# A change to a kernel

A Trainium2 kernel in raw Bass. Each change is traced through the code before it is run; then its result is given, and at the end why.

## The inputs

From the reference program:

~~~python
D_MODEL = 2048
BATCH = 1
SEQ = 256
DEPTH = 1
N_MIXERS = 2
N_META = 16
CONV_WIDTH = 31
HEAD_DIM = 64
N_HEADS = D_MODEL // HEAD_DIM
N_KV_HEADS = N_HEADS // 8
GROUP = N_HEADS // N_KV_HEADS
WINDOW = 128
BLOCK = 128
N_BUCKETS = 32
MAX_DISTANCE = 128
D_FF = ((8 * D_MODEL + 3 * 256 - 1) // (3 * 256)) * 256
QKV_WIDTH = (N_HEADS + 2 * N_KV_HEADS) * HEAD_DIM
RMS_EPS = 1e-6
LN_EPS = 1e-5
NEG_INF = -1e30
CHUNK = 64
FOX_HEADS = 8
FOX_HEAD_DIM = 128
FOX_WIDTH = FOX_HEADS * FOX_HEAD_DIM
Q_BLOCK = 128
FORGET_BIAS_INIT = 3.0
POOL_WINDOWS = (2, 4, 8, 16)
POOL_GROUPS = len(POOL_WINDOWS)
POOL_WIDTH = 1024
POOL_GROUP_DIM = POOL_WIDTH // POOL_GROUPS
N_BRANCHES = 2
IN_SPLITS = (
    FOX_WIDTH,
    2 * FOX_WIDTH,
    3 * FOX_WIDTH,
    3 * FOX_WIDTH + FOX_HEADS,
    3 * FOX_WIDTH + FOX_HEADS + POOL_WIDTH,
)
IN_COLS = 3 * FOX_WIDTH + FOX_HEADS + POOL_WIDTH + N_BRANCHES * D_MODEL
PEER_HEADS = 8
PEER_KEYS = 128
PEER_EXPERTS = PEER_KEYS * PEER_KEYS
def setup_inputs(seed=0):
    out = dict(first_inputs(seed))
    for name, value in second_inputs(seed + 1).items():
        if name != "x":
            out[name + "_2"] = value
    return out
def setup_inputs(seed=0):
    import zlib
    import numpy as np
    out = dict(_drawn_inputs(seed))
    spreads = {}
    factors = {'norm_ffn_post': 3.568,
     'norm1_g_2': 5.072,
     'q_norm_g_2': 8.0,
     'k_norm_g_2': 22.011,
     'pool_scale_2': 17.574,
     'norm2_g_2': 30.344}
    for name, (base, spread) in spreads.items():
        noise = np.random.default_rng([zlib.crc32(name.encode()), seed]).standard_normal(out[name].shape)
        drawn = base * np.exp(spread * noise) if base else spread * noise
        out[name] = jnp.asarray(drawn.astype(out[name].dtype))
    for name, factor in factors.items():
        out[name] = (out[name] * factor).astype(out[name].dtype)
    return out
~~~

## The kernel

This version passes the check below. Parts that the changes do not touch are left out, as marked.

~~~python
from contextlib import ExitStack, contextmanager
import numpy as np
import concourse.bass as bass
from concourse import mybir
D = 2048
T, META = 256, 16
TT = T // 128
KT = D // 128
L = META + T
FF = 5632
TAPS = 31
HEADS, HD = 8, 128
# ... lines 13 to 15 left out
PH, TOPK, NKEYS = 8, 16, 128
SLOTS = PH * TOPK
# ... lines 18 to 37 left out
BANKS8 = range(8)
def per_round(**signals):
    full, empty = signals.pop("full", {}), signals.pop("empty", {})
    out = dict(signals)
    out.update({f"full{b}": k for b, k in full.items()})
    out.update({f"empty{b}": k for b, k in empty.items()})
    if "used" in out:
        out["split"] = out["hi"] = out["used"]
        out["quad"] = out["used"] // 4
    return out
def each(banks, k=1):
    return {b: k for b in banks}
PER_ROUND = {
# ... lines 51 to 54 left out
    "ln": per_round(root=1, ln=7, silu=7, silu_hi=4, act=4, full=each((0, 1)), empty=each((0, 1))),
    "w_out": per_round(used=4, full={0: 1}, empty=each((0, 1))),
    "post": per_round(ssq=2, ms=2, root=2, rstd=1, xn=8, res=8, evac=8, full=each(BANKS8), empty=each(BANKS8)),
    "ffn": per_round(used=12, gate=4, hf=4, hhi=4, hlo=4, full={**each((0, 2, 4, 6), 2), **each((1, 3, 5))}, empty=each(BANKS8, 2)),
    "qk": per_round(used=4, full=each((0, 1, 2)), empty=each(range(4))),
    "forget": per_round(z_step=2, z_ln=1, logf=1, full=each((6, 7)), empty=each((6, 7))),
    "head_sums": per_round(qsq=4, root=1, rs=1, full={5: 1}, empty={5: 1}),
    "head_scales": per_round(full=each((6, 7), 4), empty=each((6, 7), 4)),
    "v": per_round(used=4, full={4: 1}, empty=each((4, 5))),
    "cum": per_round(lfb=1, full={6: 1}, empty={6: 1}),
    "score": per_round(full=each(range(4)), empty=each(range(4))),
    "softmax": per_round(negmax=1, exp=1, prob=2),
    "pin": per_round(used=4, full=each((0, 1, 2)), empty=each(range(4))),
# ... lines 68 to 76 stand in the diff
    "query": per_round(used=4, full=each((0, 1, 2)), empty=each(range(4))),
    "keys_4": per_round(full=each((4, 5)), empty=each((4, 5))),
    "keys_6": per_round(full=each((6, 7)), empty=each((6, 7))),
# ... lines 80 to 113 left out
def rooms_of(narrow, wide, start, tiles, first=(), turn=None):
    rooms = []
    turn = turn or range(narrow)
    last, times = {}, [0] * (wide + len(first))
# ... lines 118 to 125 left out
        last[r] = k
# ... lines 127 to 130 left out
    def after(self, key, k):
        base = self.base.get(key, 0)
        assert isinstance(base, int) or self.low.get(key, 0) + k > 0, (key, k)
        return base + k
    @contextmanager
    def rounds(self, engine, stage, times=1, **own):
        per = {**PER_ROUND[stage], **own}
        start, low = dict(self.base), dict(self.low)
        if times == 1:
            yield 0
            start, low = self.base, self.low
        else:
            with engine.Fori(0, times) as i:
                self.base = {**start, **{key: start.get(key, 0) + i * k for key, k in per.items()}}
                yield i
        self.base = {**start, **{key: start.get(key, 0) + times * k for key, k in per.items()}}
        self.low = {**low, **{key: low.get(key, 0) + times * k for key, k in per.items()}}
    def past(self, stage, times=1):
# ... lines 149 to 151 left out
def wait(engine, semaphore, value):
    if not (isinstance(value, int) and value <= 0):
        engine.wait_ge(semaphore, value)
def two_layers(nc, stream, dense_u, taps, columns, x, meta, b_out, g_mix_post, g_ffn, g_ffn_post, g_norm1, g_norm2, w_forget,
               forget_bias, group_w, keys, expert_u, expert_v, out):
    f32, f32r, u32 = mybir.dt.float32, mybir.dt.float32r, mybir.dt.uint32
    ACT, ALU, AX = mybir.ActivationFunctionType, mybir.AluOpType, mybir.AxisListType
    K, Q = 1024, 32
    at = (nc.sbuf_base + 63) // 64 * 64
    names = set()
    def place(name, shape, offset, dt=f32):
        assert name not in names
        names.add(name)
        return nc.alloc_sbuf_tensor_at(name, shape, dt, offset=offset)
# ... lines 166 to 186 left out
    negmax = keep("s_negmax", [128, TT * HEADS])
    den = keep("s_den", [128, TT * HEADS])
# ... lines 189 to 198 left out
    S = at
# ... lines 200 to 211 left out
    sig = place("s_sig", [128, 4, L], S + 6912)
# ... lines 213 to 233 left out
    qk = place("s_qk", [128, 2 * HEADS, T], S + 0)
# ... lines 235 to 242 left out
    row_of = place("s_row_of", [2 * HEADS, 2 * HEADS, 128], S + 33 * K)
    column_of = place("s_column_of", [128, 2 * HEADS, 2 * HEADS], S + 76 * K)
# ... lines 245 to 257 stand in the diff
    xn = place("s_xn", [128, TT, D], S + 0)
    g2_row = place("s_g2_row", [128, D], S + 32 * K)
# ... lines 260 to 264 left out
    NU, NV, NW, NH, BATCH, LAG = 5, 7, 4, 4, 4, 4
    ROUTES, GROUPS = TT * PH, TOPK // BATCH
# ... lines 267 to 324 left out
    with ExitStack() as ctx:
        bank = [ctx.enter_context(nc.psum_tensor(f"bank{b}", [128, 512], f32)) for b in range(8)]
        def sem(name):
            return ctx.enter_context(nc.semaphore(name))
# ... lines 329 to 331 left out
        panel_used = sem("panel_used")
        bank_full = [sem(f"bank_full{b}") for b in range(8)]
        bank_empty = [sem(f"bank_empty{b}") for b in range(8)]
# ... lines 335 to 365 left out
        rs_ready, of_ready = sem("rs_ready"), sem("of_ready")
        lfb_ready = sem("lfb_ready")
# ... lines 368 to 373 stand in the diff
        gates_ready = sem("gates_ready")
        distance_ready = sem("distance_ready")
# ... lines 376 to 393 left out
        def _(sp):
# ... lines 395 to 402 left out
            with sp.Fori(1, NPANELS // 4) as q:
                for s in range(4):
                    sp.wait_ge(panel_used, q * 4 + (s - 4 + 1 + 1))
                    sp.dma_start(raw[s][:, :], panels[bass.ds(q, 1), s].rearrange("a p n -> (a p) n"))\
                        .then_inc(raw_loaded[s], 16)
            for d in range(NE, 2 * DENSE):
                if d == DENSE:
                    sp.wait_ge(panel_used, NPANELS + 1 + DENSE)
# ... lines 411 to 418 left out
                else:
                    sp.wait_ge(panel_used, NPANELS + 1 + d + 1 - 2)
# ... lines 421 to 431 left out
        def _(pool):
# ... lines 433 to 458 left out
            pool.wait_ge(panel_used, 1 + 2)
# ... lines 460 to 464 left out
            pool.wait_ge(panel_used, 1 + 32 + 6)
# ... lines 466 to 484 left out
            for g, w in enumerate(POOL_WINDOWS):
                src, s = pin[:, 2 * g:2 * g + 2, :], 1
                own = src
                for k in range(g + 1):
                    dst = (win_a, win_b)[k % 2][:, :, :]
# ... lines 490 to 510 left out
            def gather_u(k):
# ... lines 512 to 521 left out
                r, _, last = u_room[k]
# ... lines 523 to 533 left out
            def gather_v(k):
# ... lines 535 to 543 left out
                r, _, last = v_room[k]
# ... lines 545 to 559 left out
        def _(act):
# ... lines 561 to 563 left out
            def split_hi(c):
                s = (c + 1) % 4
                act.wait_ge(raw_loaded[s], n.after("quad", (c + 1) // 4 + 1) * 16)
                act.wait_ge(panel_used, n.after("used", c))
                act.activation(w_hi[s % 2][:, :], raw[s][:, :], ACT.Copy).then_inc(hi_ready, 1)
            def chunk_squared(src, junk, t, c, first):
                part = slice(c * 512, (c + 1) * 512)
# ... lines 571 to 582 left out
            def early_root():
                act.activation(stat[:, 10:11], stat[:, 10:11], ACT.Sqrt)
# ... lines 585 to 590 left out
            with n.rounds(act, "norm0"):
# ... lines 592 to 598 left out
                act.activation(meta_junk[:, :], meta_sb[:, :], ACT.Square,
                               accum_out=stat[0:META, 2:3]).then_inc(ssq_ready, 1)
# ... lines 601 to 608 left out
            def gate_sigmoid(i, j):
                act.wait_ge(panel_used, n.after("used", 8 * i + 2 * j + 2))
# ... lines 611 to 617 left out
                act.activation(sig[:, j, :], source, ACT.Sigmoid, bias=col("b_g", 4 * i + j)).then_inc(bank_empty[2 * j + 1], 1)
# ... lines 619 to 628 left out
            def conv_squared(first, last):
                act.wait_ge(conv_ready, last)
                act.activation(sq[:, first:last, :], cvo[:, first:last, :], ACT.Square).then_inc(square_ready, 1)
# ... lines 632 to 673 left out
            with n.rounds(act, "ln"):
                act.wait_ge(bank_empty[1], n.after("empty1", 1))
                act.activation(rstd[:, :], rstd[:, :], ACT.Sqrt, bias=stat[:, 9:10]).then_inc(root_ready, 1)
# ... lines 677 to 702 left out
            def post(base):
                mean_root(1)
                split_hi(0)
# ... lines 706 to 713 left out
                post(4)
            def hidden_hi(blk):
# ... lines 716 to 722 stand in the diff
                        split_hi(c0)
                    if blk:
                        hidden_hi(0)
                    split_hi(c0 + 1)
                    split_hi(c0 + 2)
                    for j in range(2):
                        act.wait_ge(bank_empty[c0 + j], n.after(f"empty{c0 + j}", 1))
                        act.activation(sg[:, j, :], sg[:, j, :], ACT.Silu).then_inc(gate_ready, 1)
# ... lines 731 to 736 stand in the diff
                ffn(True)
# ... lines 738 to 745 stand in the diff
                ins.then_inc(ssq_ready, 1)
            with n.rounds(act, "post"):
                post(12)
            def copies_out(i, dst, offset):
                for j in range(4):
                    if j < 3:
                        act.wait_ge(bank_full[j], n.after(f"full{j}", 1))
                    else:
                        act.wait_ge(panel_used, n.after("used", 4))
                    act.activation(dst[:, bass.ds(i * 4 + j, 1), offset:offset + T].rearrange("p a t -> p (a t)"),
                                   bank[j][:, 0:T], ACT.Copy).then_inc(bank_empty[j], 1)
            def heads_squared(i):
                act.wait_ge(bank_empty[3], n.after("empty3", 0))
                act.activation(qsq[:, 4 * i:4 * i + 4, :], qk[:, 4 * i:4 * i + 4, :], ACT.Square).then_inc(qsq_ready, 1)
            for i in range(4):
                with n.rounds(act, "qk"):
                    for c in range(4):
                        if i or c:
# ... lines 764 to 770 stand in the diff
                    act.wait_ge(bank_full[6], n.after("full6", 1))
                    act.activation(four_z[:, :], bank[6][:, 0:T], ACT.Copy).then_inc(bank_empty[6], 1)
                    split_hi(0)
                    split_hi(1)
# ... lines 775 to 777 left out
                    act.activation(fg[:, 1, :], fg[:, 1, :], ACT.Exp, scale=-1.0).then_inc(z_step, 1)
                    act.wait_ge(z_step, n.after("z_step", 2))
                    act.activation(fg[:, 2, :], fg[:, 1, :], ACT.Ln, bias=1.0).then_inc(z_ln, 1)
            for r in range(2):
                with n.rounds(act, "pin"):
# ... lines 783 to 793 left out
                    copies_out(r, pin, PADP)
            n.past("head_scales")
            for r in range(2):
                with n.rounds(act, "v"):
                    for c in range(4):
                        split_hi(c)
                    for t in range(TT):
                        if t == 0:
                            act.wait_ge(bank_full[4], n.after("full4", 1))
                        else:
                            act.wait_ge(panel_used, n.after("used", 4))
# ... lines 805 to 819 stand in the diff
                    act.wait_ge(bank_full[b], n.after(f"full{b}", half + 1))
# ... lines 821 to 851 stand in the diff
                        for e in range(2):
                            act.wait_ge(bank_full[e], n.after(f"full{e}", 1))
                            act.activation(pts[:, e, :], bank[e][:, 0:384], ACT.Copy).then_inc(bank_empty[e], 1)
                        split_hi(r)
# ... lines 856 to 872 stand in the diff
                act.activation(a_hi[:, 4 * g:4 * g + 4, 0:T], merged[:, 4 * g:4 * g + 4, :], ACT.Copy).then_inc(merged_hi, 1)
# ... lines 874 to 884 stand in the diff
            split_hi(0)
            with n.rounds(act, "merged"):
                act.wait_ge(part_ready, n.after("part", 0))
                merged_split(3)
# ... lines 889 to 953 left out
            def spreads(g):
                act.wait_ge(hid_ready, g + 1)
                if g == 0:
                    act.wait_ge(panel_used, NPANELS + 1 + 1)
                wait(act, v_used, 4 * (g + 1 - NW))
# ... lines 959 to 973 left out
            def dense_hidden(d):
                b = 4 + (d + 2) % 4
                act.wait_ge(panel_used, NPANELS + 1 + d + 1)
# ... lines 977 to 993 left out
            def one_keys(f):
# ... lines 995 to 999 left out
                for e in range(4):
                    token = (4 * f + e) % 128
                    ins = act.activation(four[:, e * NKEYS:(e + 1) * NKEYS], iota_f[:, :], ACT.Abs, scale=-1.0,
                                         bias=slots_t[t][:, SLOTS + token:SLOTS + token + 1])
# ... lines 1004 to 1043 left out
        def _(dve):
# ... lines 1045 to 1055 left out
            def split_lo(c):
                s = (c + 1) % 4
                dve.wait_ge(hi_ready, n.after("hi", c + 1))
                dve.tensor_tensor(w_lo[s % 2][:, :], raw[s][:, :], w_hi[s % 2][:, :].bitcast(f32), ALU.subtract)\
                    .then_inc(split_ready, 1)
# ... lines 1061 to 1240 left out
            for i in range(4):
                with n.rounds(dve, "w_out"):
# ... lines 1243 to 1245 left out
                    for t in range(TT):
                        if t == 0:
                            dve.wait_ge(bank_full[0], n.after("full0", 1))
                        else:
                            dve.wait_ge(panel_used, n.after("used", 4))
                        part = slice(i * 512, (i + 1) * 512)
                        dve.tensor_tensor(yrow[:, t, part], bank[t][:, :], bout_row[:, part], ALU.add).then_inc(bank_empty[t], 1)
# ... lines 1253 to 1255 left out
            def normed_chunk(dst, row, c):
                part = slice(c * 512, (c + 1) * 512)
# ... lines 1258 to 1260 left out
            def post(row, pre_row):
                def gains(t, c):
                    part = slice(c * 512, (c + 1) * 512)
# ... lines 1264 to 1274 left out
                for c in range(4):
                    part = slice(c * 512, (c + 1) * 512)
                    for t in range(TT):
                        dve.scalar_tensor_tensor(xres[:, t, part], gained[:, t, part], stat[:, 4 + t:5 + t], xres[:, t, part],
                                                 ALU.mult, ALU.add).then_inc(res_ready, 1)
# ... lines 1280 to 1293 left out
            def ffn(first, last=False):
                def halves_added(dst, b, used, k):
                    if b % 2:
                        dve.wait_ge(panel_used, n.after("used", used))
                    else:
                        dve.wait_ge(bank_full[b], n.after(f"full{b}", k))
                    dve.tensor_reduce(dst, bank[b][:, :].rearrange("p (h t) -> p t h", h=2), AX.X, ALU.add).then_inc(bank_empty[b], 1)
                def hidden_parts(blk):
                    for j in range(2):
                        f, b = 2 * blk + j, 4 * blk + 2 + j
                        dve.wait_ge(gate_ready, n.after("gate", f + 1))
                        dve.wait_ge(bank_empty[b], n.after(f"empty{b}", 1))
                        dve.tensor_tensor(hf[:, f, :], hf[:, f, :], sg[:, j, :], ALU.mult).then_inc(hf_ready, 1)
                    for f in range(2 * blk, 2 * blk + 2):
                        dve.wait_ge(hhi_ready, n.after("hhi", f + 1))
                        dve.tensor_tensor(h_lo[:, f, :], hf[:, f, :], h_hi[:, f, :].bitcast(f32), ALU.subtract).then_inc(hlo_ready, 1)
                for blk in range(2):
                    c0 = 4 * blk
                    if blk or not first:
                        split_lo(c0)
                    if blk:
                        hidden_parts(0)
                    split_lo(c0 + 1)
                    for j in range(2):
                        halves_added(sg[:, j, :], c0 + j, c0 + 2, 1)
                    split_lo(c0 + 2)
                    split_lo(c0 + 3)
                    for j in range(2):
                        halves_added(hf[:, 2 * blk + j, :], c0 + 2 + j, c0 + 4, 1)
                split_lo(8)
                hidden_parts(1)
                for c in range(9, 11 if last else 12):
                    split_lo(c)
                for b in range(8):
                    t, c = (1, b) if b < 4 else (0, b - 4)
                    if b == 7:
                        dve.wait_ge(panel_used, n.after("used", 12))
                    else:
                        dve.wait_ge(bank_full[b], n.after(f"full{b}", 1 if b % 2 else 2))
                    dst = yrow[:, t, c * 512:(c + 1) * 512]
                    if first:
                        dve.tensor_copy(dst, bank[b][:, :]).then_inc(bank_empty[b], 1)
                    else:
                        dve.tensor_tensor(dst, dst, bank[b][:, :], ALU.add).then_inc(bank_empty[b], 1)
            with n.rounds(dve, "ffn"):
                ffn(True)
            with n.rounds(dve, "ffn", FF // 512 - 2):
                ffn(False)
            with n.rounds(dve, "ffn"):
                ffn(False, True)
            for b in range(8):
                dve.wait_ge(bank_empty[b], n.after(f"empty{b}", 0))
            dve.wait_ge(rows_loaded, 48)
# ... lines 1347 to 1357 stand in the diff
                    dve.wait_ge(small_loaded, 32)
                    dve.wait_ge(bank_full[7], n.after("full7", 1))
                    dve.tensor_tensor(fg[:, 0, :].rearrange("p (t h) -> p t h", t=TT), bank[7][:, 0:TT * HEADS].rearrange("p (t h) -> p t h", t=TT),
                                      fb[:, :].unsqueeze(1).to_broadcast([128, TT, HEADS]), ALU.add).then_inc(bank_empty[7], 1)
                    split_lo(1)
                    dve.wait_ge(z_ln, n.after("z_ln", 1))
                    link(dve.tensor_scalar(fg[:, 3, :], fg[:, 1, :], 1.0, None, ALU.add))
                    step(dve.reciprocal(fg[:, 4, :], fg[:, 3, :]))
                    link(dve.tensor_scalar(fg[:, 5, :], fg[:, 3, :], -1.0, None, ALU.add))
# ... lines 1367 to 1408 left out
            def scores(r):
                with n.rounds(dve, "score"):
                    for e in range(2):
# ... lines 1412 to 1415 left out
                        dve.tensor_scalar(bias_t[:, e, 128:384], bank[e][:, 0:256], -1.0, cq[:, HEADS + h:HEADS + h + 1],
                                          ALU.mult, ALU.add).then_inc(bank_empty[e], 1)
# ... lines 1418 to 1421 left out
                        dve.scalar_tensor_tensor(lg1[:, h, :], bank[2 + e][:, 128:384], HD ** -0.5, bias_t[:, e, 128:384],
                                                 ALU.mult, ALU.add).then_inc(bank_empty[2 + e], 1)
# ... lines 1424 to 1434 left out
            with n.rounds(dve, "v"):
# ... lines 1436 to 1446 left out
                dve.tensor_scalar(negmax[:, :], negmax[:, :], -1.0, None, ALU.mult).then_inc(negmax_ready, 1)
            def pooled(half):
                for j in range(4 * half, 4 * half + 4):
                    b = 4 + j % 4
                    dve.wait_ge(evac_hi, n.after("evac", j + 1))
                    dve.scalar_tensor_tensor(po_lo[:, j, :], bank[b][:, 0:T], col("pool_scale", j), po_hi[:, j, :].bitcast(f32),
                                             ALU.mult, ALU.subtract).then_inc(bank_empty[b], 1)
            def merged_lo(g):
                dve.wait_ge(merged_hi, n.after("merged_hi", g + 1))
                dve.tensor_tensor(a_lo[:, 4 * g:4 * g + 4, 0:T], merged[:, 4 * g:4 * g + 4, :],
                                  a_hi[:, 4 * g:4 * g + 4, 0:T].bitcast(f32), ALU.subtract).then_inc(act_ready, 1)
            def branches(i):
# ... lines 1459 to 1464 stand in the diff
                    merged_lo(0)
                    merged_lo(1)
                for j in range(4):
                    if j < 3:
# ... lines 1469 to 1476 stand in the diff
                    merged_lo(2)
                for j in range(4):
                    if j < 3:
# ... lines 1480 to 1495 stand in the diff
                        dve.tensor_tensor(lg0[:, :, :], lg0[:, :, :], den[:, 0:HEADS].unsqueeze(2).to_broadcast([128, HEADS, 128]),
# ... lines 1497 to 1505 stand in the diff
                    with n.rounds(dve, "heads"):
                        split_lo(r)
                        for e in range(2):
# ... lines 1509 to 1521 stand in the diff
                merge(i + 1)
            merge(3)
            split_lo(0)
            with n.rounds(dve, "merged"):
                merged_lo(3)
            for i in range(4):
                with n.rounds(dve, "w_out_2"):
# ... lines 1529 to 1531 left out
                    for t in range(TT):
                        if t == 0:
                            dve.wait_ge(bank_full[0], n.after("full0", 1))
                        else:
                            dve.wait_ge(panel_used, n.after("used", 4))
                        dst = xres[:, t, i * 512:(i + 1) * 512]
                        dve.tensor_tensor(dst, dst, bank[t][:, :], ALU.add).then_inc(bank_empty[t], 1)
# ... lines 1539 to 1562 left out
            def best_keys(th, half):
                keys_of = slice(half * NKEYS, (half + 1) * NKEYS)
                part = slice(half * TOPK, (half + 1) * TOPK)
# ... lines 1566 to 1572 left out
            def pairs_experts(th):
# ... lines 1574 to 1583 left out
                wait(dve, v_index_ready, th - 1)
# ... lines 1585 to 1587 left out
            def gates_softmax(th):
                mine = picked[th // PH][:, 2 * SLOTS + th % PH * TOPK:][:, 0:TOPK]
# ... lines 1590 to 1593 left out
                dve.scalar_tensor_tensor(gate_kept[th][:, :], first_key, float(SPARSE), mine, ALU.is_lt, ALU.mult).then_inc(gates_ready, 1)
# ... lines 1595 to 1601 left out
            def dot(k):
# ... lines 1603 to 1608 left out
                for h in range(2):
                    half = slice(h * D // 2, (h + 1) * D // 2)
                    ins = dve.tensor_tensor_reduce(out=u_slot[r][:, half], in0=u_slot[r][:, half],
                                                   in1=xn_late[:, half] if t else xn[:, 0, half],
                                                   scale=SHRINK, scalar=0.0, op0=ALU.mult, op1=ALU.add,
                                                   accum_out=halfdot[g % NH][:, h * BATCH + s:h * BATCH + s + 1])
# ... lines 1615 to 1622 left out
            def one_keys_2(m):
# ... lines 1624 to 1626 left out
                wait(dve, one_key_used, 2 * (m - 2))
# ... lines 1628 to 1642 left out
            def hidden(g, first=0, end=BATCH):
                th, j = four_of(g)
                dve.wait_ge(gelu_ready, g + 2 if first else g + 1)
                mine = hid[g % NH][:, first:end]
# ... lines 1647 to 1690 left out
            last = ROUTES * GROUPS - 1
# ... lines 1692 to 1725 left out
        def _(pe):
# ... lines 1727 to 1749 left out
            def feature_major(banks, tokens, c0, panels, kper, k, only=None, ready=None, between=None, double=False):
                width = len(banks) * 128
                for c in only or range(panels):
                    s = panel(c0 + c)
                    for j, b in enumerate(banks):
                        for kk in range(kper):
                            kt = c * kper + kk
                            if kt == 0:
                                into(b, k)
                            if between and (c, j, kk) in between:
                                between[c, j, kk]()
                            if ready and j == 0 and kt % 4 == 0:
                                pe.wait_ge(bank_empty[4 + kt // 4], ready[kt // 4])
                            where = slice(kk * width + j * 128, kk * width + (j + 1) * 128)
                            right = tokens(kt)
                            left, ends = (w_hi[s][:, where], w_lo[s][:, where]), (kt == 0, kt == panels * kper - 1)
                            ins = doubled(bank[b][:, :], left, right, *ends) if double else product(bank[b][:, 0:T], left, right, *ends)
                        if j == len(banks) - 1:
                            ins.then_inc(panel_used, 1)
                        elif c == panels - 1:
                            ins.then_inc(bank_full[b], 1)
# ... lines 1771 to 1787 left out
            def tokens(k):
                return a_hi[:, k, 0:T], a_lo[:, k, 0:T]
            def both_tokens(k):
# ... lines 1791 to 1829 left out
            with n.rounds(pe, "w_in"):
                for i in range(4):
                    for p in range(8):
# ... lines 1833 to 1853 left out
                        ins.then_inc(panel_used, 1)
# ... lines 1855 to 1894 left out
            def plain_panels():
                for c in range(2):
# ... lines 1897 to 1906 left out
                    ins.then_inc(panel_used, 1)
            with n.rounds(pe, "w_out"):
                plain_panels()
                token_major((0, 1), only=(2, 3), ready=lambda c, kk: kk or pe.wait_ge(act_ready, c - 1))
            with n.rounds(pe, "w_out", 3):
                token_major((0, 1), ready=lambda c, kk: kk or c > 1 or pe.wait_ge(act_ready, c + 3))
# ... lines 1913 to 1917 left out
            def ffn(between, ready):
                for blk in range(2):
                    feature_major((4 * blk, 4 * blk + 1), both_tokens, 4 * blk, 2, 8, 0, ready=None if blk else ready,
                                  between=None if blk else between, double=True)
                    feature_major((4 * blk + 2, 4 * blk + 3), both_tokens, 4 * blk + 2, 2, 8, 0, double=True)
                for f in range(4):
                    s = panel(8 + f)
                    pe.wait_ge(hlo_ready, n.after("hlo", f + 1))
                    for t in (1, 0):
                        for c in range(4):
                            b = c if t else 4 + c
                            if f == 0:
                                into(b, 1)
                            tile, where = slice(t * 128, (t + 1) * 128), slice(c * 512, (c + 1) * 512)
                            ins = product(bank[b][:, :], (h_hi[:, f, tile], h_lo[:, f, tile]),
                                          (w_hi[s][:, where], w_lo[s][:, where]), f == 0, f == 3)
                            if f == 3 and b < 7:
                                ins.then_inc(bank_full[b], 1)
                    ins.then_inc(panel_used, 1)
            with n.rounds(pe, "post"):
                rest = halves(xs)
            ready = [n.after(f"empty{b}", 0) for b in range(4, 8)]
# ... lines 1940 to 1943 left out
            with n.rounds(pe, "post"):
                rest = halves(xs)
            ready = [n.after(f"empty{b}", 0) for b in range(4, 8)]
# ... lines 1947 to 1959 left out
                        ins = pe.matmul(bank[b][:, e * T:(e + 1) * T], row_of[:, 2 * p + e, :], head_rs[:, :], start=True, stop=True)
                    ins.then_inc(bank_full[b], 1)
# ... lines 1962 to 1972 stand in the diff
                for k in range(0, KT, 4):
                    for term, a in enumerate((a_hi, a_lo)):
# ... lines 1975 to 1986 left out
            def first_four(*only):
                feature_major((0, 1, 2, 3), tokens, 0, 4, 4, 0, only=only)
# ... lines 1989 to 2038 left out
            n.past("softmax")
            def pooled(half):
                for j in range(4 * half, 4 * half + 4):
                    b, g = 4 + j % 4, j // 2
                    pe.wait_ge(mixed_ready, n.after("mixed", g + 1))
                    into(b, half)
                    for ci in range(2):
# ... lines 2046 to 2061 stand in the diff
                for r in range(HEADS // 2):
                    with n.rounds(pe, "heads"):
                        for e in range(2):
                            h = 2 * r + e
                            into(e, 0)
                            pe.transpose(bank[e][:, 0:128], lg0[:, h, :], ident[:, :])
                            pe.transpose(bank[e][:, 128:256], lg1[:, h, 0:128], ident[:, :])
                            pe.transpose(bank[e][:, 256:384], lg1[:, h, 128:256], ident[:, :]).then_inc(bank_full[e], 1)
                        gates_1((r,))
# ... lines 2071 to 2078 left out
            into(3, 0)
            with n.rounds(pe, "branches"):
# ... lines 2081 to 2087 stand in the diff
                    branches()
            n.past("merged")
            with n.rounds(pe, "w_out_2", 4):
                token_major((0, 1), ready=lambda c, kk: kk or pe.wait_ge(act_ready, 4 + c + 1))
            with n.rounds(pe, "post_2"):
                rest = halves(xn)
            ready = [n.after(f"empty{b}", 0) for b in range(4, 8)]
# ... lines 2095 to 2105 left out
            for r in range(4):
                with n.rounds(pe, "query"):
                    feature_major((0, 1, 2, 3), tokens, 0, 4, 4, 0, only=(0,), ready=None if r else ready,
                                  between=None if r else {(0, 1, 0): rest[0], (0, 2, 0): rest[1]})
# ... lines 2110 to 2114 left out
            def residual(t):
                for q in range(4):
                    for c in range(4):
                        part = slice(c * 512, (c + 1) * 512)
# ... lines 2119 to 2121 left out
            def dense_u_panel(d):
# ... lines 2123 to 2133 left out
                ins.then_inc(panel_used, 1)
            def dense_v_panel(d):
# ... lines 2136 to 2144 left out
                ins.then_inc(panel_used, 1)
# ... lines 2146 to 2170 left out
            def adds(k):
                g, q = divmod(k, 4)
                t, last = g // (PH * GROUPS), g == ROUTES * GROUPS - 1
# ... lines 2174 to 2217 left out
def laid_out(a):
# ... lines 2219 to 2227 left out
    first = w_in.reshape(-1, 128, 2048)
    gate_up = np.stack([narrow(a["ffn_w_gate"][0]), narrow(a["ffn_w_up"][0])], 1)
    ffn = np.concatenate([gate_up.reshape(FF // 512, 8, 128, 2048), a["ffn_w_down"][0].reshape(FF // 512, 4, 128, 2048)], 1)
# ... lines 2231 to 2234 left out
    merge = np.concatenate([gates[0:4], gates[4:8], wide(a["w_branch_attn_2"][0]), wide(a["w_branch_pool_2"][0])], 1)
# ... lines 2236 to 2277 left out
~~~

## The check

Each version is built for the chip and then run in the instruction-level simulator with its race detector on. The run must end, and the outputs must be finite and agree with the reference within bounds. A version can fail by a data race, a semaphore race, a deadlock, NaN or inf, wrong values, a read of memory that it has not written, or a refusal by the build. The simulator fills memory that was never written with NaN and refuses most reads of bytes that still belong to an earlier tile. The race detector takes semaphore waits and drains, with what follows from them, as order. Queue order serves between TensorE's matmuls and transposes, except in the row-tile case below; on another engine it does not order a compute instruction's write after an earlier compute instruction's read, whatever the distance. It also counts as data races, when nothing orders them, two engines on one PSUM bank and 32-partition quadrant, reads included; two matmuls from different row tiles of one tiling mode into one bank and quadrant; and two Pool instructions in which different Q7 cores both read or both write the same 16 partitions, the cores being counted from each operand's start partition. A wait on an engine's compute instruction covers its earlier compute instructions. Most reads of SBUF or PSUM bytes last written under another tensor's name are refused, padding included.

## Change 1, to the kernel above

~~~diff
--- before.py
+++ after.py
@@ -68,9 +68,9 @@
     "pool": per_round(mixed=4, evac=8, full=each(range(4, 8), 2), empty=each(range(4, 8), 2)),
     "heads": per_round(evac=2, full=each(range(4)), empty=each(range(4))),
     "merge": per_round(used=12, part=4, full=each((0, 1, 2, 4, 5, 6), 2), empty=each(BANKS8, 2)),
-    "gates_0": per_round(used=4, full=each((0, 1, 2)), empty=each(range(4))),
-    "gates_1": per_round(used=4, full=each((4, 5, 6)), empty=each(range(4, 8))),
-    "branches": per_round(used=4, part=4, full=each((0, 1, 2, 4, 5, 6)), empty=each(BANKS8)),
+    "gates_0": per_round(used=4, sig=4, full=each((0, 1, 2)), empty=each(range(4))),
+    "gates_1": per_round(used=4, sig=4, full=each((4, 5, 6)), empty=each(range(4, 8))),
+    "branches": per_round(used=4, part=4, weighed=8, full=each((0, 1, 2, 4, 5, 6)), empty=each(BANKS8)),
     "merged": per_round(merged_hi=4, act=4),
     "w_out_2": per_round(used=4, full={0: 1}, empty=each((0, 1))),
     "post_2": per_round(ssq=1, ms=1, root=1, rstd=1, evac=8, xn=8, full=each(BANKS8), empty=each(BANKS8)),
@@ -245,13 +245,14 @@
     lg0 = place("s_lg0", [128, HEADS, 128], S + 41 * K)
     lg1 = place("s_lg1", [128, HEADS, 256], S + 45 * K)
     lfb = place("s_lfb", [128, TT, HEADS, 128], S + 53 * K)
-    at_hi = place("s_at_hi", [128, HEADS, T], S + 61 * K, f32r)
-    at_lo = place("s_at_lo", [128, HEADS, T], S + 69 * K, f32r)
+    at_both = place("s_at", [128, 2, HEADS, T], S + 61 * K, f32r)
+    at_hi, at_lo = at_both[:, 0], at_both[:, 1]
     bias_t = place("s_bias_t", [128, 2, 384], S + 61 * K)
     win_a = place("s_win_a", [128, 2, PADP + T], S + 65 * K)
     win_b = place("s_win_b", [128, 2, PADP + T], S + 69 * K)
-    po_hi = place("s_po_hi", [128, 8, T], S + 24 * K, f32r)
-    po_lo = place("s_po_lo", [128, 8, T], S + 53 * K, f32r)
+    po_span = place("s_po", [128, 37, T], S + 24 * K, f32r)
+    po_hi, po_lo = po_span[:, 0:8], po_span[:, 29:37]
+    whole = place("s_whole", [128, 8, T], S + 41 * K)
     pts = place("s_pts", [128, 2, 384], S + 37 * K)
     merged = place("s_merged", [128, KT, T], S + 0)
     gate1 = place("s_gate1", [128, 4, T], S + 33 * K)
@@ -368,6 +369,7 @@
         negmax_ready, exp_ready, prob_ready = sem("negmax_ready"), sem("exp_ready"), sem("prob_ready")
         mixed_ready, part_ready = sem("mixed_ready"), sem("part_ready")
         merged_hi, xn_ready = sem("merged_hi"), sem("xn_ready")
+        sig_ready, weighed_ready = sem("sig_ready"), sem("weighed_ready")
         iota_ready = sem("iota_ready")
         xnt_ready, res_taken = sem("xnt_ready"), sem("res_taken")
         late_stored, xn_back, xres_back = sem("late_stored"), sem("xn_back"), sem("xres_back")
@@ -716,7 +718,7 @@
                 for f in range(2 * blk, 2 * blk + 2):
                     act.wait_ge(hf_ready, n.after("hf", f + 1))
                     act.activation(h_hi[:, f, :], hf[:, f, :], ACT.Copy).then_inc(hhi_ready, 1)
-            def ffn(first):
+            def ffn(first, last=False):
                 for blk in range(2):
                     c0 = 4 * blk
                     if blk or not first:
@@ -731,6 +733,8 @@
                     split_hi(c0 + 3)
                 split_hi(8)
                 hidden_hi(1)
+                if last:
+                    early_root()
                 for c in range(9, 12):
                     split_hi(c)
             with n.rounds(act, "ffn"):
@@ -738,8 +742,7 @@
             with n.rounds(act, "ffn", FF // 512 - 2):
                 ffn(False)
             with n.rounds(act, "ffn"):
-                ffn(False)
-                early_root()
+                ffn(False, True)
                 for b in range(8):
                     act.wait_ge(bank_empty[b], n.after(f"empty{b}", 2))
                     ins = turn_squared(yrow, squares_ffn, b < 4, b % 4, 0, b, 8)
@@ -764,7 +767,6 @@
                             split_hi(c)
                         if i and c == 0:
                             heads_squared(i - 1)
-                    copies_out(i, qk, 0)
             heads_squared(3)
             def log_sigmoid():
                 with n.rounds(act, "forget"):
@@ -805,15 +807,13 @@
                         act.activation(vrow[:, t, r * 512:(r + 1) * 512], bank[4 + t][:, :], ACT.Copy).then_inc(bank_empty[4 + t], 1)
             n.past("cum")
             n.past("score", HEADS // 2)
-            def exponentials():
-                with n.rounds(act, "softmax"):
-                    act.wait_ge(negmax_ready, n.after("negmax", 1))
-                    for h in range(HEADS):
-                        act.activation(lg0[:, h, :], lg0[:, h, :], ACT.Exp, bias=negmax[:, h:h + 1],
-                                       accum_out=den[:, h:h + 1])
-                        ins = act.activation(lg1[:, h, :], lg1[:, h, :], ACT.Exp, bias=negmax[:, HEADS + h:HEADS + h + 1],
-                                             accum_out=den[:, HEADS + h:HEADS + h + 1])
-                    ins.then_inc(exp_ready, 1)
+            def exponentials(heads):
+                for h in heads:
+                    act.activation(lg0[:, h, :], lg0[:, h, :], ACT.Exp, bias=negmax[:, h:h + 1],
+                                   accum_out=den[:, h:h + 1])
+                    ins = act.activation(lg1[:, h, :], lg1[:, h, :], ACT.Exp, bias=negmax[:, HEADS + h:HEADS + h + 1],
+                                         accum_out=den[:, HEADS + h:HEADS + h + 1])
+                return ins
             def pooled(half):
                 for j in range(4 * half, 4 * half + 4):
                     b = 4 + j % 4
@@ -821,31 +821,26 @@
                     act.activation(po_hi[:, j, :], bank[b][:, 0:T], ACT.Copy, scale=col("pool_scale", j)).then_inc(evac_hi, 1)
             def gates_0(i):
                 for j in range(4):
-                    if j < 3:
-                        act.wait_ge(bank_full[j], n.after(f"full{j}", 1))
-                    else:
-                        act.wait_ge(panel_used, n.after("used", 4))
-                    act.activation(merged[:, bass.ds(i * 4 + j, 1), :].rearrange("p a t -> p (a t)"), bank[j][:, 0:T], ACT.Sigmoid)\
-                        .then_inc(bank_empty[j], 1)
+                    act.wait_ge(bank_empty[j], n.after(f"empty{j}", 1))
+                    mine = merged[:, bass.ds(i * 4 + j, 1), :].rearrange("p a t -> p (a t)")
+                    act.activation(mine, mine, ACT.Sigmoid).then_inc(sig_ready, 1)
             def gates_1():
-                wait(act, part_ready, n.after("part", 0))
                 for j in range(4):
-                    b = 4 + j
-                    if j < 3:
-                        act.wait_ge(bank_full[b], n.after(f"full{b}", 1))
-                    else:
-                        act.wait_ge(panel_used, n.after("used", 4))
-                    act.activation(gate1[:, j, :], bank[b][:, 0:T], ACT.Sigmoid).then_inc(bank_empty[b], 1)
+                    act.wait_ge(bank_empty[4 + j], n.after(f"empty{4 + j}", 1))
+                    act.activation(gate1[:, j, :], gate1[:, j, :], ACT.Sigmoid).then_inc(sig_ready, 1)
             with n.rounds(act, "gates_0"):
                 with n.rounds(act, "pool"):
                     split_hi(0)
                     split_hi(1)
-                    exponentials()
-                    split_hi(2)
+                    with n.rounds(act, "softmax"):
+                        act.wait_ge(negmax_ready, n.after("negmax", 1))
+                        exponentials(range(4))
+                        split_hi(2)
+                        exponentials(range(4, HEADS)).then_inc(exp_ready, 1)
                     pooled(0)
                     split_hi(3)
+                    pooled(1)
                     gates_0(0)
-                    pooled(1)
             with n.rounds(act, "gates_1"):
                 for r in range(HEADS // 2):
                     with n.rounds(act, "heads"):
@@ -856,17 +851,18 @@
                         for e in range(2):
                             act.wait_ge(bank_full[2 + e], n.after(f"full{2 + e}", 1))
                             act.activation(at_hi[:, 2 * r + e, :], bank[2 + e][:, 0:T], ACT.Copy).then_inc(evac_hi, 1)
+                split_hi(4)
                 gates_1()
             with n.rounds(act, "branches"):
-                for c in range(4):
+                for c in range(1, 4):
                     split_hi(c)
             def merge(i):
                 with n.rounds(act, "gates_0"):
-                    for c in range(4):
+                    for c in range(5):
                         split_hi(c)
                     gates_0(i)
                 with n.rounds(act, "gates_1"):
-                    for c in range(4):
+                    for c in range(1, 5):
                         split_hi(c)
                     gates_1()
             def merged_split(g):
@@ -874,11 +870,12 @@
             with n.rounds(act, "merge", 2) as i:
                 merge(i + 1)
                 with n.rounds(act, "branches"):
-                    for c in range(4):
+                    for c in range(1, 4):
                         split_hi(c)
             merge(3)
             with n.rounds(act, "branches"):
-                for c in range(4):
+                merged_split(0)
+                for c in range(1, 4):
                     split_hi(c)
                     if c < 3:
                         merged_split(c)
@@ -1347,11 +1344,20 @@
             dve.wait_ge(gnorm1_loaded, 16)
             with n.rounds(dve, "post"):
                 post(gffn_row, gnorm1_row)
+            def halves_out(dst, first):
+                for j in range(4):
+                    if j < 3:
+                        dve.wait_ge(bank_full[first + j], n.after(f"full{first + j}", 1))
+                    else:
+                        dve.wait_ge(panel_used, n.after("used", 4))
+                    dve.tensor_reduce(dst(j), bank[first + j][:, :].rearrange("p (h t) -> p t h", h=2), AX.X, ALU.add)\
+                        .then_inc(bank_empty[first + j], 1)
             for i in range(4):
                 with n.rounds(dve, "qk"):
                     for c in range(4):
                         if i or c:
                             split_lo(c)
+                    halves_out(lambda j: qk[:, 4 * i + j, :], 0)
             dve.tensor_reduce(fold[:, :], ident[:, :].rearrange("p (q h) -> p h q", q=4)[:, 0:HEADS, :], AX.X, ALU.add).then_inc(fold_ready, 1)
             def log_sigmoid():
                 with n.rounds(dve, "forget"):
@@ -1459,6 +1465,9 @@
                 last = isinstance(i, int) and i == 3
                 def merged_tile(j):
                     return merged[:, 4 * i + j, :] if isinstance(i, int) else merged[:, bass.ds(i * 4 + j, 1), :].rearrange("p a t -> p (a t)")
+                def tile_added(b):
+                    dve.tensor_reduce(whole[:, b, :], bank[b][:, :].rearrange("p (h t) -> p t h", h=2), AX.X, ALU.add)\
+                        .then_inc(bank_empty[b], 1)
                 split_lo(0)
                 split_lo(1)
                 if last:
@@ -1469,8 +1478,10 @@
                         dve.wait_ge(bank_full[j], n.after(f"full{j}", 1))
                     else:
                         dve.wait_ge(panel_used, n.after("used", 2))
-                    dve.wait_ge(bank_empty[j], n.after(f"empty{j}", 0))
-                    dve.tensor_tensor(merged_tile(j), merged_tile(j), bank[j][:, 0:T], ALU.mult).then_inc(bank_empty[j], 1)
+                    tile_added(j)
+                    dve.wait_ge(sig_ready, n.after("sig", j - 7))
+                    dve.wait_ge(bank_empty[j], n.after(f"empty{j}", 1))
+                    dve.tensor_tensor(merged_tile(j), merged_tile(j), whole[:, j, :], ALU.mult).then_inc(weighed_ready, 1)
                 split_lo(2)
                 split_lo(3)
                 if last:
@@ -1480,16 +1491,19 @@
                         dve.wait_ge(bank_full[4 + j], n.after(f"full{4 + j}", 1))
                     else:
                         dve.wait_ge(panel_used, n.after("used", 4))
-                    dve.wait_ge(bank_empty[4 + j], n.after(f"empty{4 + j}", 0))
-                    dve.tensor_tensor(gate1[:, j, :], gate1[:, j, :], bank[4 + j][:, 0:T], ALU.mult).then_inc(bank_empty[4 + j], 1)
+                    tile_added(4 + j)
+                    dve.wait_ge(sig_ready, n.after("sig", j - 3))
+                    dve.wait_ge(bank_empty[4 + j], n.after(f"empty{4 + j}", 1))
+                    dve.tensor_tensor(gate1[:, j, :], gate1[:, j, :], whole[:, 4 + j, :], ALU.mult).then_inc(weighed_ready, 1)
                 for j in range(4):
-                    dve.wait_ge(bank_empty[4 + j], n.after(f"empty{4 + j}", 1))
+                    dve.wait_ge(weighed_ready, n.after("weighed", 4 + j + 1))
                     dve.tensor_tensor(merged_tile(j), merged_tile(j), gate1[:, j, :], ALU.add).then_inc(part_ready, 1)
                 dve.wait_ge(part_ready, n.after("part", 4))
             with n.rounds(dve, "gates_0"):
                 with n.rounds(dve, "pool"):
                     split_lo(0)
                     split_lo(1)
+                    split_lo(2)
                     with n.rounds(dve, "softmax"):
                         dve.wait_ge(exp_ready, n.after("exp", 1))
                         link(dve.reciprocal(den[:, :], den[:, :]))
@@ -1497,9 +1511,9 @@
                                           ALU.mult).then_inc(prob_ready, 1)
                         dve.tensor_tensor(lg1[:, :, :], lg1[:, :, :], den[:, HEADS:].unsqueeze(2).to_broadcast([128, HEADS, 256]),
                                           ALU.mult).then_inc(prob_ready, 1)
-                    split_lo(2)
                     pooled(0)
                     split_lo(3)
+                    halves_out(lambda j: merged[:, j, :], 0)
                     pooled(1)
             with n.rounds(dve, "gates_1"):
                 for r in range(HEADS // 2):
@@ -1509,13 +1523,18 @@
                             dve.wait_ge(evac_hi, n.after("evac", e + 1))
                             dve.tensor_tensor(at_lo[:, 2 * r + e, :], bank[2 + e][:, 0:T], at_hi[:, 2 * r + e, :].bitcast(f32),
                                               ALU.subtract).then_inc(bank_empty[2 + e], 1)
+                halves_out(lambda j: gate1[:, j, :], 4)
             with n.rounds(dve, "branches"):
                 branches(0)
             def merge(i):
-                for stage in ("gates_0", "gates_1"):
-                    with n.rounds(dve, stage):
-                        for c in range(4):
-                            split_lo(c)
+                with n.rounds(dve, "gates_0"):
+                    for c in range(4):
+                        split_lo(c)
+                    halves_out(lambda j: merged[:, bass.ds(i * 4 + j, 1), :].rearrange("p a t -> p (a t)"), 0)
+                with n.rounds(dve, "gates_1"):
+                    for c in range(4):
+                        split_lo(c)
+                    halves_out(lambda j: gate1[:, j, :], 4)
                 with n.rounds(dve, "branches"):
                     branches(i)
             with n.rounds(dve, "merge", 2) as i:
@@ -1962,11 +1981,12 @@
             for i in range(4):
                 with n.rounds(pe, "qk"):
                     if i == 0:
-                        feature_major((0, 1, 2, 3), tokens, 0, 4, 4, 0, ready=ready, between={(0, 1, 0): rest[0], (0, 2, 0): rest[1]})
+                        feature_major((0, 1, 2, 3), both_tokens, 0, 4, 4, 0, ready=ready, between={(0, 1, 0): rest[0], (0, 2, 0): rest[1]},
+                                      double=True)
                     else:
-                        feature_major((0, 1, 2, 3), tokens, 0, 4, 4, 0, only=(0,))
+                        feature_major((0, 1, 2, 3), both_tokens, 0, 4, 4, 0, only=(0,), double=True)
                         head_sums(i - 1)
-                        feature_major((0, 1, 2, 3), tokens, 0, 4, 4, 0, only=(1, 2, 3))
+                        feature_major((0, 1, 2, 3), both_tokens, 0, 4, 4, 0, only=(1, 2, 3), double=True)
             with n.rounds(pe, "forget"):
                 pe.wait_ge(wf_loaded, 16)
                 into(6, 0)
@@ -2046,16 +2066,18 @@
                         ins = pe.matmul(bank[b][:, 0:T], group_sb[:, g, ci, (j % 2) * 128:(j % 2 + 1) * 128], mixed[:, 2 * g + ci, :],
                                         start=ci == 0, stop=ci == 1)
                     ins.then_inc(bank_full[b], 1)
+            def gates_0(*only):
+                feature_major((0, 1, 2, 3), both_tokens, 0, 4, 4, 0, only=only, double=True)
             def gates_1(only=None):
-                feature_major((4, 5, 6, 7), tokens, 0, 4, 4, 0, only=only)
+                feature_major((4, 5, 6, 7), both_tokens, 0, 4, 4, 0, only=only, double=True)
             def branches():
-                feature_major((0, 1, 2, 3), lambda k: (at_hi[:, k, :], at_lo[:, k, :]), 0, 2, 4, 0)
-                feature_major((4, 5, 6, 7), lambda k: (po_hi[:, k, :], po_lo[:, k, :]), 2, 2, 4, 0)
+                feature_major((0, 1, 2, 3), lambda k: at_both[:, :, k, :], 0, 2, 4, 0, double=True)
+                feature_major((4, 5, 6, 7), lambda k: po_span[:, k:k + 30:29, :], 2, 2, 4, 0, double=True)
             with n.rounds(pe, "gates_0"):
                 with n.rounds(pe, "pool"):
-                    first_four(0, 1)
+                    gates_0(0, 1)
                     pooled(0)
-                    first_four(2, 3)
+                    gates_0(2, 3)
                     pooled(1)
             pe.wait_ge(prob_ready, 2)
             with n.rounds(pe, "gates_1"):
@@ -2081,7 +2103,7 @@
                 branches()
             with n.rounds(pe, "merge", 3):
                 with n.rounds(pe, "gates_0"):
-                    first_four(0, 1, 2, 3)
+                    gates_0(0, 1, 2, 3)
                 with n.rounds(pe, "gates_1"):
                     gates_1()
                 with n.rounds(pe, "branches"):
~~~

### Trace

1. The diff in order.
 - `PER_ROUND`: `sig=4` in `gates_0` and `gates_1`, `weighed=8` in `branches`. The `merge` line is context.
 - Buffers: `at_both`, `po_span`, and new `whole` at S+41K.
 - Two new semaphores.
 - ACT `ffn`: `early_root` moves earlier.
 - ACT `copies_out(i, qk, 0)` goes; DVE `halves_out` takes over banks 0-3.
 - Softmax splits into two halves. Sigmoids become in-place on `merged` and `gate1`.
 - ACT's split for the first `branches` slot moves into `gates_1`.
 - DVE `branches` goes through `whole`, `sig_ready` and `weighed_ready`.
 - PE uses `double=True` for qk, gates and branches.

2. Views. `at_both` is 2·8·256·4 = 16 KiB, S+61K to 77K, so `at_lo` still starts at 69K. `po_span` tile 29 starts at 24K+29K = 53K, the old `po_lo`. The slice `k:k+30:29` names k and k+29; at k=7 that is 7 and 36, inside 37. Both halves are written through the same tensor names. The moving operand is 2·256 = 512 columns into one 2 KiB bank, which the Trainium skill's TensorE page allows. These agree.

3. `whole`, 41K to 49K, lies over `lg0` and `lg1`. Does a PE transpose still read them when `tile_added` writes? `tile_added` follows a wait on `bank_full` or `panel_used` of the branches matmuls, which PE issues after its transposes, and a wait covers earlier instructions. Placements in the omitted lines 260-264 cannot be checked.

4. qk. DVE writes `qk` after `bank_full` or `used 4`. ACT's `heads_squared` waits `bank_empty[3]`, now incremented by DVE after tile 3, so all four tiles are covered. PE refills banks only after `into`. ACT split 0 of stage i waits for stage i-1's panels only, and DVE evacuates before its own `split_lo(0)`: no cycle.

5. Splits. `split_hi(4)` waits `quad + 2` and `used + 4`, the same values as `split_hi(0)` one stage later. The merge issues 0-4, 1-4, 1-3, which is 12 panels. `merged_split(0)` overwrites `a_hi` while gates may be reading? `split_hi(4)` has already waited for all four gates_1 panels, so it is ordered.

6. Pool stage. PE: panels 0,1, pooled(0), panels 2,3, pooled(1). ACT: split 2 waits used+2, then the remaining exponentials, pooled(0), split 3, pooled(1), sigmoids. DVE: splits 0,1,2, softmax, pooled(0), split 3, `halves_out`, pooled(1). Panel 3 needs split 2, issued on DVE before it waits for `exp_ready`. No cycle.

7. ACT lost `wait(act, part_ready, ...)` in `gates_1`. Its new wait on `bank_empty[4+j]` meets DVE's `halves_out`, issued after the previous branches adds, so the reads of `merged` in `merged_split` are covered too.

8. Counters through `rounds`. With times=2, the base of a key is `start + i * k` only `for key, k in per.items()`. `per` for `merge` holds used, split, hi, quad, part, full and empty; neither `sig` nor `weighed`. At loop entry sig=8 and weighed=8. In the body, nested rounds add 8 to sig, giving 16. Trip i=0: `sig` waits 9+j and 13+j, right; `weighed` waits 8+4+j+1 = 13+j, right. Trip i=1: the same constants, where the true values are sig 17+j and 21+j and weighed 21+j. After the loop, the base falls back to 8 for both, so `merge(3)` waits sig 9+j, 13+j and weighed 13+j, while the true weighed value is 29+j. All those waits are already met.

9. Does the stale `sig` wait leave a race? In trip 1, DVE `split_lo(1)` of branches waits for `hi + 2`, which is ACT's `split_hi(1)` of branches, issued after both sets of sigmoids. A wait covers earlier instructions of that engine, so the sigmoids are ordered by this. The stale sig wait is harmless here.

10. Does the stale `weighed` wait leave a race? The adds read `merged_tile(j)` and `gate1[:, j, :]`.
 - `merged` products: DVE issues `split_lo(2)` after them. PE's fourth panel needs that split, and DVE waits for that panel through `bank_full[4]`. Covered.
 - `gate1` products 0,1,2: the wait `bank_empty[7]` n+1 is met by `tile_added(7)`, issued after them. Covered.
 - `gate1` product 3: it is the last instruction before the adds. The following waits are only `weighed_ready >= 13..16`, while the count already stands at 16 at the start of trip 1. The fourth add reads `gate1[:, 3, :]` with nothing between but the three other adds, none awaited.
 So the write of `gate1[:, 3]` and its read by the add have no semaphore or drain between them in trip 1 and in `merge(3)`. The Trainium skill's VectorE page warns that the DRAIN does not make a same-engine read-after-write safe; its measurement had adjacent instructions, but the checker takes order from waits and drains only.

11. Other same-engine hazards: `whole` is written again next round after the `part_ready` wait, hi waits and PE waits, which follow the products. `gate1` is rewritten after the `part_ready` wait; the `merge` line carries part=4, so that value is right.

12. Nature of the failure: the low waits are satisfied rather than blocked, so no deadlock. Only DVE increments `weighed_ready`, in order, so different increments do not compete. Values in a simulator run would likely be right. The forecast is a data race on VectorE in the second trip of the merge loop, on `gate1[:, 3, :]`, because `merge` lacks `weighed`.

Verdict before the run: it fails with a data race (chance of passing: 6 in 100).

### Result

The version failed with a data race.

~~~text
RaceCondition: Single-core race (core 0)
READ(s_gate1_131) without proper synchronization with prior op WRITE(s_gate1_131) which is DVE instruction #1076, but this READ is only synchronized with DVE instructions through #1075.
Prior Instruction I-8217 : DVE TensorTensor wait:S[bank_empty7]>=R[DVE_tmp_8207] out=[dt.float32@s_gate1_131_set+768:[[1024, 128], [1, 256]]] in=[dt.float32@s_gate1_131_set+768:[[1024, 128], [1, 256]], dt.float32@s_whole_128_set+1792:[[2048, 128], [1, 256]]] op=AluOpType.mult  update:S[weighed_ready]++1
Current Instruction I-8225 : DVE TensorTensor wait:S[weighed_ready]>=16 out=[dt.float32@s_merged_130_set:R[DVE_tmp_8112][[4096, 128], [1, 256]]] in=[dt.float32@s_merged_130_set:R[DVE_tmp_8112][[4096, 128], [1, 256]], dt.float32@s_gate1_131_set+768:[[1024, 128], [1, 256]]] op=AluOpType.add  update:S[part_ready]++1
~~~

## Trying a fix

Steps 8 and 10 found this fault: I-8225 is the fourth add, whose stale `weighed_ready` wait of 16 is already met, so the product I-8217, DVE instruction #1076, stays uncovered. The repair gives the `merge` line `weighed=8`, and `sig=8` for the same slip.

~~~diff
--- before.py
+++ after.py
@@ -68,5 +68,5 @@
     "pool": per_round(mixed=4, evac=8, full=each(range(4, 8), 2), empty=each(range(4, 8), 2)),
     "heads": per_round(evac=2, full=each(range(4)), empty=each(range(4))),
-    "merge": per_round(used=12, part=4, full=each((0, 1, 2, 4, 5, 6), 2), empty=each(BANKS8, 2)),
+    "merge": per_round(used=12, part=4, sig=8, weighed=8, full=each((0, 1, 2, 4, 5, 6), 2), empty=each(BANKS8, 2)),
     "gates_0": per_round(used=4, sig=4, full=each((0, 1, 2)), empty=each(range(4))),
     "gates_1": per_round(used=4, sig=4, full=each((4, 5, 6)), empty=each(range(4, 8))),
~~~

Each merge trip has eight sigmoids and eight products. The last add's wait becomes 16, 24 and 32 over the two trips and `merge(3)`, exactly the counts that its products reach, so each add waits for its own product. No wait exceeds the increments issued, so no deadlock should follow. The remaining risks are a fault in `merge(3)` or later that the stopped run hid, such as omitted placements beside `whole`, and a few more loop-dependent register values. Chance of passing: 88 in 100.

The patched version passed the check.

The run confirms that with both counts on the `merge` line the kernel passes the check; it was not run on a chip. This cures the fault: the last add again waits for its own product. It gives up no part of the change and needs no further mend at a printed place. `sig=8` was never tested alone, so the run does not show that it was needed. The forecast's 16, 24 and 32 recount correctly.

## Why change 1 failed

The deciding rule, from the check's own terms, is that on VectorE order comes only from waits and drains, so queue order does not order a read after a write. Before the change each product raised `bank_empty`, and `merge` carried two of those per trip, so the add's wait moved with the loop.

Harm on a chip is unclear: the Trainium skill's VectorE page measures stale adjacent reads but says that one intervening DVE op removed the effect, and three adds intervene here.

The trace in hindsight. Steps 8 and 10 decided it, and they hold. Step 10 cites the page's warning but omits its finding that one intervening op removed the effect. Step 3 left the placements unseen, and steps 4, 6 and 10 rest partly on the left-out `panel` and `into`; the pass of the patched version supports these for the simulator only. The stale `sig` count of step 9 is gone in the patched version.

To carry over. When a stage nested in a looped stage gains a semaphore count, check that the enclosing stage's entry carries the summed count too. Otherwise the waits from the second trip on, and after the loop, can be already met.
